# A change to a kernel

A Trainium2 kernel in Tile. Each change is traced through the code before it is run; then its result is given, and at the end why.

## The inputs

From the reference program:

~~~python
D_MODEL = 1024
BATCH = 1
SEQ = 1024
DEPTH = 1
HEAD_DIM = 64
RET_HEADS = 8
ATTN_HEADS = 8
ATTN_KV_HEADS = 2
ATTN_GROUP = ATTN_HEADS // ATTN_KV_HEADS
RET_WIDTH = RET_HEADS * HEAD_DIM
ATTN_WIDTH = ATTN_HEADS * HEAD_DIM
KV_WIDTH = ATTN_KV_HEADS * HEAD_DIM
MIX_WIDTH = RET_WIDTH + ATTN_WIDTH
IN_PROJ_WIDTH = 4 * RET_WIDTH + ATTN_WIDTH + 2 * KV_WIDTH
CHUNK = 128
WINDOW = 128
BLOCK = 128
PLE_DIM = 256
FFN_HIDDEN = ((8 * D_MODEL + 767) // 768) * 256
ALPHA = (2.0 * DEPTH) ** 0.25
BETA = (8.0 * DEPTH) ** -0.25
LN_EPS = 1e-5
GN_EPS = 1e-5
NEG_INF = -1e30
kernel_name = "hybrid_retention_swa_deepnorm_encoder"
_drawn_inputs = setup_inputs
def setup_inputs(seed: int = 0) -> dict:
    key = jax.random.key(seed)
    ks = jax.random.split(key, 18)
    nrm = lambda k, shape, scale: jax.random.normal(k, shape, jnp.float32) * scale
    base_log2 = -5.0 - jnp.arange(RET_HEADS, dtype=jnp.float32)
    return {
        "x": nrm(ks[0], (BATCH, SEQ, D_MODEL), 1.0),
        "p": nrm(ks[1], (DEPTH, BATCH, SEQ, PLE_DIM), 1.0),
        "w_in": nrm(ks[2], (DEPTH, D_MODEL, IN_PROJ_WIDTH), D_MODEL ** -0.5),
        "ret_decay_fwd": base_log2[None] + nrm(ks[3], (DEPTH, RET_HEADS), 0.1),
        "ret_decay_bwd": base_log2[None] + nrm(ks[4], (DEPTH, RET_HEADS), 0.1),
        "ret_gn_gain": 1.0 + nrm(ks[5], (DEPTH, RET_WIDTH), 0.02),
        "attn_sink": nrm(ks[6], (DEPTH, ATTN_HEADS), 0.5),
        "w_out": nrm(ks[7], (DEPTH, MIX_WIDTH, D_MODEL), BETA * MIX_WIDTH ** -0.5),
        "ln1_gain": 1.0 + nrm(ks[8], (DEPTH, D_MODEL), 0.02),
        "ln1_bias": nrm(ks[9], (DEPTH, D_MODEL), 0.02),
        "w_ffn_gate": nrm(ks[10], (DEPTH, D_MODEL, FFN_HIDDEN), D_MODEL ** -0.5),
        "w_ffn_up": nrm(ks[11], (DEPTH, D_MODEL, FFN_HIDDEN), D_MODEL ** -0.5),
        "w_ffn_down": nrm(ks[12], (DEPTH, FFN_HIDDEN, D_MODEL), BETA * FFN_HIDDEN ** -0.5),
        "w_ple_proj": nrm(ks[13], (DEPTH, PLE_DIM, D_MODEL), BETA * PLE_DIM ** -0.5),
        "w_ple_gate": nrm(ks[14], (DEPTH, D_MODEL, D_MODEL), D_MODEL ** -0.5),
        "ln2_gain": 1.0 + nrm(ks[15], (DEPTH, D_MODEL), 0.02),
        "ln2_bias": nrm(ks[16], (DEPTH, D_MODEL), 0.02),
    }
def setup_inputs(seed=0):
    import zlib
    import numpy as np
    out = dict(_drawn_inputs(seed))
    spreads = {}
    factors = {'ret_gn_gain': 8.0,
     'attn_sink': 8.0,
     'ln1_gain': 2.96,
     'ln1_bias': 2.809,
     'ln2_gain': 2.864,
     'ln2_bias': 2.858}
    for name, (base, spread) in spreads.items():
        noise = np.random.default_rng([zlib.crc32(name.encode()), seed]).standard_normal(out[name].shape)
        drawn = base * np.exp(spread * noise) if base else spread * noise
        out[name] = __import__('jax').numpy.asarray(drawn.astype(out[name].dtype))
    for name, factor in factors.items():
        out[name] = (out[name] * factor).astype(out[name].dtype)
    return out
~~~

## The kernel

This version passes the check below. Parts that the changes do not touch are left out, as marked.

~~~python
import concourse.bass as bass
import concourse.tile as tile
from concourse import mybir
F32 = mybir.dt.float32
F32R = mybir.dt.float32r
AF = mybir.ActivationFunctionType
ALU = mybir.AluOpType
AX = mybir.AxisListType
PSUM = bass.MemoryType.PSUM
P = 128
S = 1024
D = 1024
KT = D // P
NT = S // P
HF = 512
NPAIR = 4
HID = 2816
NHID = HID // P
# ... lines 19 to 28 left out
C_W = 902
C_MF, C_MB = 902, 1030
def layer(tc, xT, xn, w_first, w_mt, w_rv, w_out, w_pg, w_pe, pT, w_gu, w_dn,
          consts, dec_b, dec_c, sink, gng, lnp, out):
    nc = tc.nc
    act, dve, pool, pe, sp = nc.scalar, nc.vector, nc.gpsimd, nc.tensor, nc.sync
# ... lines 35 to 37 left out
    cp = ent(tc.tile_pool(name="cp", bufs=1))
    ps = ent(tc.tile_pool(name="ps", bufs=2, space=PSUM))
    cstack = ent(contextlib.ExitStack())
    big = cstack.enter_context(tc.tile_pool(name="big", bufs=1))
    wp = cstack.enter_context(tc.tile_pool(name="wp", bufs=4))
    uid = [0]
    def nm(s):
        uid[0] += 1
        return f"{s}{uid[0]}"
    def bank(tag, shape=(P, HF)):
        tag = ROLE[tag]
        return ps.tile(list(shape), F32, tag=tag, bufs=NB[tag], name=nm("b" + tag))
    NB = {"mm": 2, "s": 2, "t": 2, "o": 2}
    ROLE = {t: t for t in NB}
    def split(raw, hi, lo):
        act.activation(hi, raw, AF.Copy)
        dve.tensor_tensor(lo, raw, hi.bitcast(F32), ALU.subtract)
    recent = [None]
    def mm3(o, lh, ll, rh, rl, start, stop):
        pe.matmul(o, lh, rh, start=start, stop=False)
        pe.matmul(o, lh, rl, start=False, stop=False)
# ... lines 59 to 63 left out
    last = {}
    def cmm(key, *args, **kw):
        ins = pe.matmul(*args, **kw)
        if key in last:
            tc.add_manual_dep(ins.ins, last[key], mybir.DependencyInfo(
                mybir.DependencyClass.NoSync, mybir.DependencyReason.DATA), reason="accumulation order")
        last[key] = ins.ins.name
    def rawt(w):
        return wp.tile([P, w], F32, tag="raw", bufs=2, name=nm("raw"))
# ... lines 73 to 88 left out
    def a_tile(shape, name, tag=None, dt=F32):
        turnA[0] += tag is None
        return big.tile(list(shape), dt, tag=tag or f"A{turnA[0] % 2}", bufs=4, name=nm(name))
    def big16(shape=(P, 2, 2, S)):
        return big.tile(list(shape), F32R, tag="H", bufs=4, name=nm("H"))
    bp = cstack.enter_context(contextlib.ExitStack())
    bpool = bp.enter_context(tc.tile_pool(name="bp", bufs=1))
    def bt(shape, tag, bufs=None, dt=F32):
# ... lines 97 to 100 left out
    for _ in range(WARM):
# ... lines 102 to 110 left out
        for kt in range(KT):
# ... lines 112 to 144 left out
    cst = cp.tile([P, C_W], F32, name="cst")
# ... lines 146 to 220 left out
    later, side, ticks = [], [], [0]
    def take(k):
        for _ in range(min(k, len(queue))):
# ... lines 224 to 229 left out
    def mtile(idx, evac):
        hold = {}
        def load():
            hold["w"] = unit2(w_mt[idx])
# ... lines 234 to 243 left out
    def enqueue(tiles):
        def both(f, g):
            f()
            g()
        for f in tiles[0][0]:
            f()
        for n, (_, steps) in enumerate(tiles):
# ... lines 251 to 255 left out
    spare = [bt([P, S], "states")]
# ... lines 257 to 265 left out
    def proj_rv():
        wr = []
        def load(kt):
            r = rawt(HF)
            sp.dma_start(r, w_rv[kt])
            t = a_tile([P, 2, HF], "A", "A1" if kt < 4 else "A0", F32R) if kt < 6 else \
                bt([P, 2, HF], ("pt", "qq")[kt - 6], dt=F32R)
            split(r, t[:, 0, :], t[:, 1, :])
            wr.append(t)
# ... lines 275 to 307 left out
    class Retention:
# ... lines 309 to 356 left out
        def scores(self, hh):
            pt = self.pt[hh] = bt([P, 2, 4, P], "pt")
            dq = self.dq[hh]
            bb = [bank("s", (P, 4, P)) for _ in range(2)]
# ... lines 361 to 408 left out
    class Attention:
# ... lines 410 to 412 left out
        def scores(self, n):
# ... lines 414 to 418 left out
            lo, hi = span(n)
# ... lines 420 to 441 left out
        def turn(self, n):
            assert n in self.ready
            lo, hi = span(n)
# ... lines 445 to 452 left out
        def values(self, n):
            hh, j = divmod(n, 4)
            lo, hi = span(n)
# ... lines 456 to 465 left out
    dr = ent(tc.tile_pool(name="dr", bufs=1, space=bass.MemoryType.DRAM))
# ... lines 467 to 470 left out
    def put(x, o, dst):
        behind(act.activation(o[:, 0, :], x, AF.Copy))
        behind(dve.tensor_tensor(o[:, 1, :], x, o[:, 0, :].bitcast(F32), ALU.subtract))
        sp.dma_start(dst, o.bitcast(F32))
    def presplit_small(n, o, start):
        hold = []
        def load():
            r = rawt(2 * HF)
            hold.append(r)
            if n < 2:
                for j in range(4):
                    sp.dma_start(r[:, j * 2 * P:(j + 1) * 2 * P], pT[4 * n + j])
            else:
                sp.dma_start(r, w_pe[n - 2])
# ... lines 485 to 487 left out
    def presplit_out(kt, ops, start, gap, raws=()):
        hold = []
        def load():
            for j in range(2):
                r = raws[j] if j < len(raws) else rawt(2 * HF)
                sp.dma_start(r, w_out[kt + 4 * j])
                hold.extend([r[:, :HF], r[:, HF:]])
# ... lines 495 to 502 left out
    def presplit_gate():
        first, other = ([a_tile([P, 2, HF], "pre", t) for _ in range(2)] for t in ("A1", "A0"))
        ops = [a_tile([P, 2, HF], "pro", "A1", F32R) for _ in range(2)]
        n = [0]
        def load(k):
            for j in range(2):
                sp.dma_start((other if k == 1 else first)[j], w_pg[j, k])
        def steps(k):
            raw = other if k == 1 else first
            (a11, a21), (a12, a22) = ([raw[j][:, i, :] for i in range(2)] for j in range(2))
            def s(p, x, *sums):
                def f():
                    for a in sums:
                        behind(dve.tensor_tensor(*a))
                    put(x, ops[n[0] % 2], pgd[p - 1, k])
                    n[0] += 1
                return f
# ... lines 520 to 527 left out
        at = [2 + 3.4 * k for k in range(12)] + [55 + 2.5 * k for k in range(2)] + [60 + 2.2 * k for k in range(7)] + \
            [75 + 2.3 * k for k in range(9)]
        return [(ticks[0] + t, f) for t, f in zip(at, k0 + k1 + k2 + k3, strict=True)]
    def pair_of(f, g):
        def both():
            f()
            g()
        return both
    ys = [None] * 8
    def ytile(k):
        if ys[k] is None:
            ys[k] = a_tile([P, S], "y", "A0" if k < 4 else "A1")
        return ys[k]
    def project(i):
        hold = {}
        def get(k):
            if k not in hold:
                if k == 0:
                    hold[k] = bt([P, S], "rk", 2)
                elif k == 1:
                    hold[k] = [None, None]
                else:
                    hold[k] = [bt([P, S], "aq", 3, F32R) if (i, j) != (1, 0) else spare[1] for j in range(2)]
                if len(hold) == 3:
                    pairs.append((hold[0], hold[1], hold[2]))
            return hold[k]
        def rq_half(h):
            get(1)[h] = bt([P, 2, HF], f"rq{h}")
            return get(1)[h]
        return [mtile(3 * i - 2, lambda b, h: ev_rk(b, get(0), h)),
                mtile(3 * i - 1, lambda b, h: ev_rq(b, rq_half(h))),
                mtile(3 * i, lambda b, h: ev_aq(b, get(2), h, i))]
# ... lines 560 to 567 left out
    def run(steps, total):
        shares = steps.count(None)
        done = n = 0
        for f in steps:
            if f is None:
# ... lines 573 to 578 left out
    with tc.manual_schedule(engines={mybir.EngineType.PE}):
        enqueue([mtile(0, ev_av), proj_rv(), *project(1), *project(2), *project(3), gate(0), gate(1), gate(2), gate(3)])
        spare.append(bt([P, S], "aq", 3, F32R))
        twin = lambda t: t.rearrange("p (a b) -> p a b", a=2)
        ops = [twin(spare[1]), a_tile([P, 2, HF], "pro", "A0", F32R)]
        side.extend(presplit_out(0, ops, 17.5, 4))
        side.extend(presplit_out(1, ops, 44, 4, spare[:1]))
# ... lines 586 to 591 left out
        assert not side and not later
        y0 = ytile(0)
        side.extend(presplit_gate())
# ... lines 595 to 597 left out
        Q, X = (lambda q: (r.scores, q)), (lambda q: (r.turn, q))
        Y, E = (lambda q: (r.out, q)), (lambda q: (r.evict, q))
        run([K(0), F, K(1), F, F, (r.kv,), Q(0), F, (r.scan,), F, F, F, Y(0), E(0), Q(1),
             F, M(0), (decay_q, 1), F, (decay_k, 1, 0), Y(1), X(0), E(1), (decay_k, 1, 1), F, F], 48)
        V = []
        for i in range(1, NPAIR):
            assert i == 1 or not side, len(side)
# ... lines 605 to 607 left out
            if i == 2:
                late = [ytile(6), ytile(7)]
                op = twin(late[1].bitcast(F32R))
                side.extend(presplit_out(2, [op], 2, 3.5, late[:1]))
                side.extend(presplit_small(0, op, 30) + presplit_small(1, op, 38))
            elif i == 3:
                op = twin(bt([P, S], "aq", 3, F32R))
                side.extend(presplit_out(3, [op], 4, 3.5, [bt([P, S], "rk", 2)]))
                side.extend(presplit_small(2, op, 32) + presplit_small(3, op, 40))
            G = [(f, i + 1, *x) for f, x in ((decay_q, ()), (decay_k, (0,)), (decay_k, (1,)))] if i + 1 < NPAIR else \
                [(lambda: None,)] * 3
            run([*V, K(0), M1, F, K(1), sco(0), F, (r.kv,), Q(0), F, sco(1), X1, F, trn(0), sco(2), (r.scan,), F, trn(1),
                 sco(3), F, val(0), val(1), F, trn(2), sco(4), F, trn(3), sco(5), F,
                 Y(0), E(0), val(2), val(3), Q(1), F, G[0], trn(4), sco(6), M(0), F, G[1], trn(5), sco(7), F,
# ... lines 622 to 625 left out
    cpool = cstack.enter_context(tc.tile_pool(name="cpool", bufs=1, reuse_waits="tile"))
    def ct(shape, tag, bufs=None, dt=F32):
        return cpool.tile(list(shape), dt, tag=tag, bufs=bufs, name=nm(tag))
    ROLE.update(mm="t", t="mm")
# ... lines 630 to 632 left out
    ytmp = [ct([P, HF], "sg", 2) for _ in range(2)]
    def mm3c(o, lh, ll, rh, rl, start, stop):
        pe.matmul(o, lh, rh, start=start, stop=False, skip_group_check=True)
        pe.matmul(o, lh, rl, start=False, stop=False, skip_group_check=True)
        pe.matmul(o, ll, rh, start=False, stop=stop, skip_group_check=True)
    nstream = [0]
    fetched = []
    def stream(src):
        nstream[0] += 1
        t = wp.tile([P, 2, HF], F32R, tag="w", bufs=4, name=nm("w")) if nstream[0] % 2 else ct([P, 2, HF], "u", 4, F32R)
        sp.dma_start(t.bitcast(F32), src)
        fetched.append(t)
    def operands(k):
        return [fetched.pop(0) for _ in range(k)]
    sets = {"a": ("mm", "mm", "s", "s"), "b": ("t", "t", "o", "o")}
    def four(k):
        return [bank(t) for t in sets[k]]
    def product(p, banks, first, stat, side=(), outer=False):
        w = operands(4)
        for kt in range(4 if outer else 0):
# ... lines 653 to 655 left out
            if kt < len(side):
                side[kt]()
        for k in range(0 if outer else 4):
# ... lines 659 to 661 left out
            if k < len(side):
                side[k]()
# ... lines 664 to 667 left out
        for kt in range(4):
            stream(wod[p - 1, kt])
    def big_op():
        return big16((P, 2, 4, HF))
    def halfop(t, kt, x):
        split(x, t[:, 0, kt, :], t[:, 1, kt, :])
    out_w(1)
    out_w(2)
    a11, a12, s1o, s2o = (big_op() for _ in range(4))
    yx = [r[:, i, :] for r in (ct([P, 2, HF], "ln", 2) for _ in range(2)) for i in range(2)]
    for kt in range(4):
        halfop(a11, kt, A(1, 1, kt))
    for kt in range(4):
        halfop(a12, kt, A(1, 2, kt))
    for kt in range(4):
        dve.tensor_tensor(yx[kt], A(2, 1, kt), A(2, 2, kt), ALU.subtract)
        halfop(s1o, kt, yx[kt])
        dve.tensor_tensor(yx[kt], yx[kt], A(1, 1, kt), ALU.subtract)
        halfop(s2o, kt, yx[kt])
    s4o, s3o, a22 = (ct([P, 2, 4, HF], t, dt=F32R) for t in ("h0a", "h2", "h3"))
    for kt in range(4):
# ... lines 689 to 691 left out
    for kt in range(4):
        dve.tensor_tensor(ytmp[kt % 2], A(1, 1, kt), A(2, 1, kt), ALU.subtract)
        halfop(s3o, kt, ytmp[kt % 2])
    accs = [None] * NT
    stts = [ct([P, 16], "stt", 8) for _ in range(NT)]
    def half(t, h):
        return accs[t][:, halves[h]]
    def load_x(t):
        accs[t] = a_tile([P, D], "acc")
        for h in range(2):
            sp.dma_start(half(t, h), xn[t, h])
# ... lines 703 to 706 left out
    def halfsum(t, h):
        act.activation(ct([P, HF], "sg", 2), half(t, h), AF.Copy, accum_out=stts[t][:, h:h + 1])
    def ln1_stats(t):
        stt = stts[t]
        dve.tensor_scalar(stt[:, 12:13], stt[:, 0:1], stt[:, 1:2], -1.0 / D, ALU.add, ALU.mult)
        for h in range(2):
            act.activation(ct([P, HF], "sg", 2), half(t, h), AF.Square, bias=stt[:, 12:13], accum_out=stt[:, 2 + h:3 + h])
    def ln1_var(t):
# ... lines 715 to 717 left out
        pool.tensor_tensor(stt[:, 15:16], stt[:, 14:15], cst[:, C_MH:C_MH + 1], ALU.pow)
# ... lines 719 to 736 left out
    def load_ln(k):
        r = []
        for j in range(2):
            g = ct([P, D], "ln", 2)
            sp.dma_start(g, lnp[2 * k + j].partition_broadcast(P))
            r.append(g)
        return r
    HB = {}
    def hslot(i, j):
        HB[i, j] = ct([P, 2, 4, HF], ("h0a", "h0b", "h2", "h3")[2 * j + i], dt=F32R)
    def to_hT(t, tags="to"):
        tt = slice((t % 4) * P, (t % 4 + 1) * P)
        for q in range(2):
            hh = HB[q, t // 4]
            tb = bank(tags[q], (P, 4, P))
# ... lines 752 to 754 left out
            act.activation(hh[:, 0, :, tt], tb, AF.Copy)
            dve.tensor_tensor(hh[:, 1, :, tt], tb, hh[:, 0, :, tt].bitcast(F32), ALU.subtract)
    def times_alpha(t):
        act.activation(accs[t], accs[t], AF.Copy, scale=ALPHA)
    X = four("a")
    product(1, X, True, a11)
    part = ct([P, 8, HF], "h0b")
    s1, nu = [part[:, k, :] for k in range(4)], [part[:, 4 + k, :] for k in range(4)]
    for k in range(4):
        act.activation(s1[k], X[k], AF.Copy)
    out_w(6)
    product(2, X, False, a12)
    c11 = [r[:, i * HF:(i + 1) * HF] for r in (rawt(2 * HF), rawt(2 * HF)) for i in range(2)]
    for k in range(4):
        act.activation(c11[k], X[k], AF.Copy)
# ... lines 770 to 772 left out
    Z = four("b")
    product(6, Z, True, s2o)
    for k in range(4):
        dve.scalar_tensor_tensor(nu[k], Z[k], -1.0, s1[k], ALU.mult, ALU.subtract)
    for k in range(4):
        scaled_x(4 + k, 0, s1[k])
        scaled_x(4 + k, 1, s1[k], ALU.subtract)
# ... lines 780 to 782 left out
    X = four("a")
# ... lines 784 to 786 left out
    for k in range(4):
        scaled_x(k, 0, c11[k])
# ... lines 789 to 799 left out
    def side7(k):
        to_hT(k, ("mm", "s"))
        if k:
            halfsum(3 + k, 1)
        dve.tensor_tensor(half(4 + k, 1), half(4 + k, 1), Z[k], ALU.subtract)
        if k == 0:
            ln1_end(3)
        elif k == 1:
            ln1_scale(3)
    product(7, Z, False, s3o, [lambda k=k: side7(k) for k in range(4)])
    halfsum(7, 1)
    product(4, Z, False, a22)
    ln1_steps(range(4, NT), 0, Z, lambda t: times_alpha(t - 4))
# ... lines 813 to 815 left out
    ad = dr.tile([NHID // 2, 4, P, 2, HF], F32, name="ad")
    TT = {}
    arena8 = big16((P, 8, 2, HF // 2)).bitcast(F32).rearrange("p a b c -> p a (b c)")
    def t_sums():
        for n in (1, 2, 3):
            TT[n] = big16((P, 2, 4, HF))
        hi = lambda i, j, c: HB[i, j][:, 0, c, :].bitcast(F32)
        lo = lambda i, j, c: HB[i, j][:, 1, c, :].bitcast(F32)
        hold = {}
        def both(x, left, right, c):
            dve.tensor_tensor(x, hi(*left, c), hi(*right, c), ALU.subtract)
            dve.tensor_tensor(x, x, lo(*left, c), ALU.add)
            dve.tensor_tensor(x, x, lo(*right, c), ALU.subtract)
        def less(x, left, c):
            dve.tensor_tensor(x, hi(*left, c), x, ALU.subtract)
            dve.tensor_tensor(x, x, lo(*left, c), ALU.add)
        def put(n, x, c):
            split(x, TT[n][:, 0, c, :], TT[n][:, 1, c, :])
        def span(q):
            return slice(2 * q, 2 * q + 2)
        def sums(n, q):
            c = span(q)
            if n == 1:
                hold[q] = ct([P, 2, HF], "ln", 2)
            x = hold[q] if n != 3 else arena8[:, c, :]
            if n == 3:
                both(x, (1, 1), (0, 1), c)
            elif n == 1:
                both(x, (0, 1), (0, 0), c)
            else:
                less(x, (1, 1) if n == 2 else (1, 0), c)
        def parts(n, q):
            if n == 4 and q == 0:
                TT[4] = ct([P, 2, 4, HF], "h2", dt=F32R)
            put(n, hold[q] if n != 3 else arena8[:, span(q), :], span(q))
        return [lambda f=f, n=n: [f(n, q) for q in range(2)] for n in (1, 2, 3, 4) for f in (sums, parts)]
    def gate_w(p, kts=range(4)):
        for kt in kts:
            stream(pgd[p - 1, kt])
    def load_p(t):
        pt = ct([P, 2, 2 * P], "p", 2, F32R)
        sp.dma_start(pt.bitcast(F32), ptd[t // 2][:, :, (t % 2) * 2 * P:(t % 2 + 1) * 2 * P])
        return pt
    def embed(t, h, x, wpe, tag, pt):
        b2 = bank(tag)
# ... lines 861 to 863 left out
        sg = ct([P, HF], "sg", 2)
        act.activation(sg, x, AF.Sigmoid)
        dve.tensor_tensor(sg, sg, b2, ALU.mult)
        sl = slice(h * HF, (h + 1) * HF)
        dve.tensor_tensor(accs[t][:, sl], accs[t][:, sl], sg, ALU.add)
        zstores.append(lambda: sp.dma_start(zd[t][:, sl], accs[t][:, sl]))
    zstores = []
    def store_z(upto):
        while len(zstores) > upto:
            zstores.pop(0)()
    def add4(out_, left, right):
        for k in range(4):
            dve.tensor_tensor(out_[k], left[k], right[k], ALU.add)
    X = four("a")
# ... lines 878 to 886 left out
    s1 = [r[:, i * HF:(i + 1) * HF] for r in (rawt(2 * HF), rawt(2 * HF)) for i in range(2)]
    for k in range(4):
        act.activation(s1[k], X[k], AF.Copy)
# ... lines 890 to 902 left out
        for kt in range(4):
# ... lines 904 to 909 left out
    first_tile(3)
    for k in range(2, 4):
        steps[k]()
    gate_w(6)
    Z = four("b")
    product(5, Z, True, TT[1], steps[4:6], True)
    store_z(0)
    gate_w(7)
    pt = {t: load_p(t) for t in range(2)}
    Y = four("a")
    product(6, Y, True, TT[2], steps[6:8])
    es3.close()
    gate_w(4)
    u2 = [arena8[:, 4 + k, :] for k in range(4)]
    add4(u2, s1, Y)
    product(7, Y, False, TT[3])
    gate_w(3)
    c22 = [arena8[:, k, :] for k in range(4)]
    add4(c22, s1, Y)
    add4(c22, c22, Z)
    for h in (1, 0):
        for q in range(2):
            stream(ped[h, q])
# ... lines 933 to 978 stand in the diff
                sp.dma_start(r, w_gu[2 * self.n + i, m])
                for j in range(2):
# ... lines 981 to 993 stand in the diff
            src = {1: lambda: a(0, 0), 2: lambda: a(0, 1), 4: lambda: a(1, 1), 5: lambda: s[1], 6: lambda: s[0],
# ... lines 995 to 1004 stand in the diff
                dve.tensor_tensor(fsum[1], fsum[0], x[:, :Q], ALU.subtract)
                dve.tensor_tensor(fsum[2], x[:, :Q], y[:, :Q], ALU.subtract)
            def whole():
                t = take_op()
                split(xy()[0], t[:, 0, :], t[:, 1, :])
                f.update({1: (t, 0), 2: (t, Q)})
            def put(q, src, beside=None):
                t, h = (f[beside][0], 1) if beside else (take_op(), 0)
                c = slice(h * Q, (h + 1) * Q)
                split(src, t[:, 0, c], t[:, 1, c])
                f[q] = t, h * Q
            def last():
                x, y = xy()
# ... lines 1018 to 1068 stand in the diff
                mm3c(b, w[:, 0, c], w[:, 1, c], r[:, 0, kt, :], r[:, 1, kt, :], first and kt == 0, kt == 3)
            free_op(w)
        def finish(self, name, m):
            c = self.ev[name]
            if m == 0:
                act.activation(c[:, 0, :], c[:, 0, :], AF.Silu)
            else:
# ... lines 1076 to 1093 stand in the diff
            elif p == 2:
                add("c11", "s1", X)
# ... lines 1096 to 1121 stand in the diff
    def g_unit(n, p, m, k):
# ... lines 1123 to 1152 stand in the diff
    wpe = [operands(2) for h in (1, 0)][::-1]
    n = 0
    for k, upto in enumerate((2, 4, 8, 12)):
        c = slice(k * P, (k + 1) * P)
        for kt in range(4):
            mm3c(Z[k], HB[1, 1][:, 0, kt, c], HB[1, 1][:, 1, kt, c], w3[kt][:, 0, :], w3[kt][:, 1, :], False, kt == 3)
        dve.tensor_tensor(u2[k], u2[k], Z[k], ALU.add)
        for t, h, tag in LASTS[n:upto]:
            embed(t, h, (s1 + c22 if h else [None] * 4 + u2)[t], wpe[h], tag, pt[t])
            n += 1
            if max(pt) < 7 and all(x[0] != t for x in LASTS[n:]):
                pt[max(pt) + 1] = load_p(max(pt) + 1)
            store_z(2)
        for m, i in ([], [(0, 0)], [(1, 0), (0, 1), (1, 1)], [])[k]:
            pairs2[0].load(m, (i,))
    store_z(0)
    es1.close()
    SEG = [list(range(0, 5)), list(range(5, NP))]
    AIN = {1: (3, 1), 2: (1, 1), 3: (1, 0), 4: (0, 1), 5: (2, 0), 6: (0, 0), 7: (3, 0)}
    rings = {"op": [], "a": [], "chain": [], "b": []}
    turn = {k: 0 for k in rings}
    def slot(ring):
        r = rings[ring]
        turn[ring] += 1
        return r[(turn[ring] - 1) % len(r)]
    def arena(ring, t, n):
        rings[ring] += [t[:, k] for k in range(n)]
    def arenas_a():
        arena("a", rawt(2 * HF).rearrange("p (a b) -> p a b", a=2), 2)
        arena("a", rawt(2 * HF).rearrange("p (a b) -> p a b", a=2), 2)
        for _ in range(2):
            arena("a", ct([P, 2, HF], "ln", 2), 2)
    def op_arena(t, n=4):
        arena("op", t, n)
    def b_w(n, i, j):
        return w_dn[2 * n + 2 - i][:, (j - 1) * HF:j * HF]
    blk, dops = {}, {}
    def bload(key, ring, n, i, j):
        t = blk[key] = slot(ring)
        sp.dma_start(t, b_w(n, i, j))
# ... lines 1193 to 1195 left out
    def dload(p, n):
        c, m = AIN[p]
        t = blk["A", p, n] = slot("a")
        sp.dma_start(t, ad[n, c, :, m, :])
        if p == 1:
            bload(("T", n), "chain", n, 1, 1)
        elif p == 2:
            bload(("B", p, n), "b", n, 2, 1)
        elif p == 3:
            bload(("B", p, n), "b", n, 2, 2)
        elif p == 7:
            badd(bload(("B", p, n), "b", n, 1, 2), n, 2, 2)
        elif p == 5:
            badd(blk["T", n], n, 1, 2)
        elif p == 6:
            badd(blk["T", n], n, 2, 2)
        elif p == 4:
            badd(blk["T", n], n, 2, 1)
    def dprep(p, n):
        ops = []
        for x in (blk["A", p, n], blk["T", n] if p in (1, 5, 6, 4) else blk["B", p, n]):
            t = slot("op")
            split(x, t[:, 0, :], t[:, 1, :])
            ops.append(t)
        dops[p, n] = ops
# ... lines 1221 to 1227 left out
    accd, R, later = [], [], []
    def load_acc():
        accd.append(a_tile([P, D], "acc"))
        sp.dma_start(accd[-1], zd[len(accd) - 1])
    def pop():
        for f in later.pop(0):
            f()
    def half(t, h):
        return accd[t][:, hs[h]]
    def addto(t, h, b, op=ALU.add, done=False):
# ... lines 1238 to 1243 left out
        elif done:
            act.activation(ct([P, HF], "sg", 2), half(t, h), AF.Copy, accum_out=stts[t][:, h:h + 1])
# ... lines 1246 to 1249 left out
    def squares(t):
        stt = stts[t]
        for h in range(2):
            act.activation(ct([P, HF], "sg", 2), half(t, h), AF.Square, bias=stt[:, 12:13], accum_out=stt[:, 2 + h:3 + h])
# ... lines 1254 to 1261 left out
    def rstd(t):
# ... lines 1263 to 1266 left out
        pool.tensor_tensor(stt[:, 15:16], stt[:, 14:15], cst[:, C_MH:C_MH + 1], ALU.pow)
# ... lines 1268 to 1271 left out
    def scale(t):
        for h in range(2):
            x = half(t, h)
            dve.scalar_tensor_tensor(x, x, stts[t][:, 15:16], ln2[1][:, hs[h]], ALU.mult, ALU.add)
            sp.dma_start(out[t][:, hs[h]], x)
# ... lines 1277 to 1303 left out
    GRP = {1: 0, 2: 0, 5: 1, 3: 1, 6: 2, 7: 2, 4: 2}
    def dpost(p, s, t):
        last = s == len(SEG) - 1
        b = dbank[s, GRP[p]][t]
        if p == 1:
            if s == 0:
                if t % 2 == 0:
                    R.append([wp.tile([P, 2, HF], F32, tag="w", bufs=4, name=nm("R")) for _ in range(2)])
                act.activation(R[t // 2][0][:, t % 2], b, AF.Copy)
            else:
                r, n = (x[:, t % 2] for x in R[t // 2])
                dve.tensor_tensor(r, r, b, ALU.add)
                act.activation(n, r, AF.Copy, scale=-1.0)
                for tt, h, x in ((t, 0, r), (t + 4, 1, n), (t, 1, n)):
                    later.append([lambda o=half(tt, h), x=x: pool.dma_start(o, x, accum_op=ALU.add)])
        elif p == 2:
            addto(t + 4, 0, b, done=last)
        elif p == 5:
            addto(t, 1, b)
        elif p == 6:
            addto(t + 4, 1, b, ALU.subtract)
        elif p == 3:
            addto(t + 4, 1, b, done=last)
            if last:
# ... lines 1328 to 1330 left out
            if last and t == 3:
                f, m, w = ([x[i] for x in map(ln2_steps, range(4, NT))] for i in range(3))
                q = [None] + [lambda u=u: squares(u) for u in range(5, NT)]
                later.extend([[], [q[1], f[0]], [m[0], q[2], f[1]], [w[0], m[1], q[3], f[2]], [w[1], m[2], f[3]], [m[3]],
                              [w[2], w[3]]])
                later[-1].extend(lambda u=u: sp.dma_start(out[u], accd[u]) for u in range(4, NT))
        elif p == 7:
            addto(t, 1, b, ALU.subtract, done=last)
# ... lines 1339 to 1342 left out
    dsets = (("s", "t"), ("o", "mm"))
    dunits = []
    def d_units(p, s):
        k, first, grp, last = (s, GRP[p]), p in (1, 5, 6), SEG[s], (p, s) == seq[-1]
        def mm(n):
            if first and n == grp[0]:
                tg = dsets[which[k]]
                dbank[k] = [bank(tg[t // 2]) for t in range(4)]
            if (p, s) == seq[-2]:
# ... lines 1352 to 1355 left out
                elif n != grp[-2]:
                    dmm(p, n, k, range(4), False, False)
            elif not last:
                dmm(p, n, k, range(4), first and n == grp[0], n == grp[-1])
            elif n == grp[-1]:
# ... lines 1361 to 1363 left out
                while later:
                    pop()
                tail(products)
        def post(n):
            if n == grp[-1] and not last:
                for t in range(4):
                    dpost(p, s, t)
        for n in grp:
            dunits.append((lambda n=n: dload(p, n), lambda n=n: dprep(p, n), lambda n=n: mm(n), lambda n=n: post(n)))
    for p, s in seq:
        d_units(p, s)
    NG, ND = len(gunits), len(dunits)
    ln2 = []
    done = [0, 0]
    def ahead(what, upto):
        while done[what] < min(upto, len(dunits)):
            dunits[done[what]][what]()
            done[what] += 1
    items = [(u, *x) for u, g in enumerate(gunits) for x in g[0]]
    debt = [0.0]
    def ahead_g(k, upto):
        units = [g[3] for g in gunits] + [2.72]
        room = units[k + 1] - gunits[k][4] - debt[0] if k >= 0 else 100.0
        while items and items[0][0] < upto and items[0][1] <= len(oslots) and (items[0][2] <= room or items[0][0] <= k + 1):
            room -= items[0][2]
            items.pop(0)[3]()
        debt[0] = max(0.0, -room)
    def load_ln2():
        for j in range(2):
            g = ct([P, D], "u", 4)
            sp.dma_start(g, lnp[2 + j].partition_broadcast(P))
            ln2.append(g)
    def d_step(k):
        dunits[k][2]()
        dunits[k][3]()
        if later and k < ND - 13:
            pop()
        while stores and stores[0][0] <= NG + k:
            stores.pop(0)[1]()
        pa = min(10, 5 + k // 3)
        ahead(0, k + 1 + pa + 4)
        ahead(1, k + 1 + pa)
        if later and ND - 13 <= k < ND - 6:
            pop()
        if k in (2, 3, 4, 5, 8, 9, 10, 11):
            load_acc()
        if k == ND - 24:
            load_ln2()
    ET = mybir.EngineType
    with tc.manual_schedule(engines={ET.PE, ET.DVE, ET.Activation, ET.Pool, ET.SP}):
# ... lines 1414 to 1446 stand in the diff
        for k in range(ND):
            d_step(k)
    es.close()
def const_table():
    import numpy as np
    c = np.zeros((P, C_MB + P), np.float32)
    s = np.arange(P, dtype=np.float32)[:, None]
    k = np.arange(P, dtype=np.float32)[None, :]
    c[:, C_ID:C_ID + P] = np.eye(P)
    c[:, C_DP:C_DP + P] = np.maximum(k - s, 0)
    c[:, C_DN:C_DN + P] = np.maximum(s - k, 0)
    c[:, C_MF:C_MF + P] = k >= s
    c[:, C_MB:C_MB + P] = k <= s
    c[:, C_BD:C_BD + 2] = np.arange(2)[None, :] == (s // 64)
    c[:, C_QD:C_QD + P] = np.where(s < 64, k + 1, P - k)
    d = np.abs(np.arange(NKT, dtype=np.float32)[None, :] - P - s)
    c[:, C_BASE:C_BASE + NKT] = np.where(d <= P, -d, np.float32(-1e33))
    c[:, C_KF] = P - 1 - s[:, 0]
    c[:, C_KB] = s[:, 0]
    c[:, C_MH] = -0.5
    c[:, C_TWO] = 2.0
    return c
def kernel(**inputs):
# ... lines 1470 to 1472 left out
    a = {k: np.asarray(v) for k, v in inputs.items()}
# ... lines 1474 to 1484 left out
    for i in range(4):
        rows.append(wo[i * P:(i + 1) * P])
        rows.append(np.concatenate([wo[512 + 64 * i:576 + 64 * i], wo[768 + 64 * i:832 + 64 * i]], axis=0))
# ... lines 1488 to 1515 left out
    for k, v in arrays.items():
# ... lines 1517 to 1524 left out
~~~

## The check

Each version is built for the chip and then run in the instruction-level simulator with its race detector on. The run must end, and the outputs must be finite and agree with the reference within bounds. A version can fail by a data race, a semaphore race, a deadlock, NaN or inf, wrong values, a read of memory that it has not written, or a refusal by the build. The simulator fills memory that was never written with NaN and refuses most reads of bytes that still belong to an earlier tile. Tile gives a tile its slot at its first write; tiles of one tag take their slots in the order in which the code first writes them, while other ready work may be reordered; a deadlock over slots is found when the kernel is built.

## Change 1, to the kernel above

~~~diff
--- before.py
+++ after.py
@@ -933,46 +933,46 @@
     product(4, Y, False, TT[4], outer=True)
     add4(s1, s1, Y)
     RIGHT = {1: HB[0, 0], 2: HB[1, 0], 3: HB[1, 1], 4: TT[4], 5: TT[1], 6: TT[2], 7: TT[3]}
-    sarena = arena8
     ptags = ("mm", "s", "t", "o")
     Q = HF // 2
-    FINE = ((1, 6, 5), (7, 2), (4, 3))
-    FROM = 2
-    evs, nev = [], [0]
+    FINE = ((1, 5, 2), (6,), (7,), (4, 3))
+    FROM = {2: 2, 4: 3}
     oslots = []
-    fright, fsum = {}, []
-    def pair_tile():
-        nev[0] += 1
-        return evs[(nev[0] - 1) % len(evs)]
+    frights, fsum = {}, []
+    TAGS = {0: "t", 1: "o", 2: "mm", 4: "s"}
+    homes, sums2 = {}, []
+    def next_homes():
+        h = dict(homes)
+        homes.update(s1=h["spare"], c11=h["u3"], u2=h["c11"], u3=h["c22"], c22=h["s1"], spare=h["u2"])
+        homes.update(c21=homes["s1"], c12=homes["u2"])
     def take_op():
         return oslots.pop(0)
     def free_op(t):
         oslots.append(t)
-    def fine_right(R):
-        x = cst[:, 0:HF].rearrange("p (k c) -> p k c", k=2)
+    def fine_right(p, places):
+        R = RIGHT[p]
         def blk(i, j, part):
             return R[:, part, 2 * i:2 * i + 2, j * Q:(j + 1) * Q]
-        def both(left, right):
-            dve.tensor_tensor(x, blk(*left, 0).bitcast(F32), blk(*right, 0).bitcast(F32), ALU.subtract)
-            dve.tensor_tensor(x, x, blk(*left, 1).bitcast(F32), ALU.add)
-            dve.tensor_tensor(x, x, blk(*right, 1).bitcast(F32), ALU.subtract)
-        def less(left):
-            dve.tensor_tensor(x, blk(*left, 0).bitcast(F32), x, ALU.subtract)
-            dve.tensor_tensor(x, x, blk(*left, 1).bitcast(F32), ALU.add)
-        for q, (i, j) in {1: (0, 0), 2: (1, 0), 3: (1, 1)}.items():
-            fright[q] = blk(i, j, 0), blk(i, j, 1)
-        other = a_tile([P, 2, 2, Q], "fine", dt=F32R)
-        fright[7] = other[:, 0], other[:, 1]
-        fright[5] = tuple(ct([P, 2, Q], "sg", 2, F32R) for _ in range(2))
-        fright[6] = tuple(ct([P, 2, Q], "p", 2, F32R) for _ in range(2))
-        fright[4] = blk(0, 1, 0), blk(0, 1, 1)
-        return [lambda: (both((1, 1), (0, 1)), split(x, *fright[7])), lambda: (both((0, 1), (0, 0)), split(x, *fright[5])),
-                lambda: (less((1, 1)), split(x, *fright[6])), lambda: (less((1, 0)), split(x, *fright[4]))]
+        f = frights[p] = {q: (blk(*ij, 0), blk(*ij, 1)) for q, ij in {1: (0, 0), 2: (1, 0), 3: (1, 1)}.items()}
+        f.update(zip((7, 5, 6), places))
+        f[4] = blk(0, 1, 0), blk(0, 1, 1)
+        def make(q, left, right):
+            x = fsum[3]
+            for kt in range(2):
+                (lh, ll), (rh, rl) = ([v[:, kt, :].bitcast(F32) for v in side] for side in (left, right))
+                dve.tensor_tensor(x, lh, rh, ALU.subtract)
+                dve.tensor_tensor(x, x, ll, ALU.add)
+                dve.tensor_tensor(x, x, rl, ALU.subtract)
+                split(x, *(v[:, kt, :] for v in f[q]))
+        b = lambda i, j: (blk(i, j, 0), blk(i, j, 1))
+        return [lambda: make(7, b(1, 1), b(0, 1)), lambda: make(5, b(0, 1), b(0, 0)),
+                lambda: make(6, b(1, 1), f[5]), lambda: make(4, b(1, 0), f[6])]
     stores = []
     class Pair:
         def __init__(self, n):
             self.n = n
-            self.raw, self.ops, self.bank, self.ev, self.s, self.fine = {}, {}, {}, {}, {}, {}
+            self.raw, self.ops, self.bank, self.ev, self.s, self.fb = {}, {}, {}, {}, {}, {}
+            self.fine = {2: {}, 4: {}}
         def load(self, m, part=(0, 1)):
             for i in part:
                 r = rawt(2 * HF) if i == 0 else ct([P, D], "ln", 2)
@@ -981,13 +981,13 @@
                     self.raw[m, i, j] = r[:, j * HF:(j + 1) * HF]
         def sums(self, p, m):
             a = lambda i, j: self.raw[m, i, j]
-            s = self.s.setdefault(m, [sarena[:, 4 * m + k, :] for k in range(4)])
+            s = self.s.setdefault(m, [sums2[m][:, 0, :], sums2[m][:, 1, :], a(1, 0), sums2[m][:, 0, :]])
             if p == 6:
                 dve.tensor_tensor(s[1], a(1, 0), a(1, 1), ALU.add)
                 dve.tensor_tensor(s[0], s[1], a(0, 0), ALU.subtract)
             else:
-                dve.tensor_tensor(s[2], a(0, 0), a(1, 0), ALU.subtract)
-                dve.tensor_tensor(s[3], a(0, 1), s[0], ALU.subtract)
+                dve.tensor_tensor(a(1, 0), a(0, 0), a(1, 0), ALU.subtract)
+                dve.tensor_tensor(s[0], a(0, 1), s[0], ALU.subtract)
         def prep(self, p, m):
             a = lambda i, j: self.raw[m, i, j]
             s = self.s.get(m)
@@ -995,10 +995,10 @@
                    7: lambda: s[2], 3: lambda: s[3]}[p]()
             t = self.ops[p, m] = take_op()
             split(src, t[:, 0, :], t[:, 1, :])
-        def prep_fine(self, part):
-            f = self.fine
+        def prep_fine(self, p, part):
+            f = self.fine[p]
             def xy():
-                return [self.raw[m, 0, 1] for m in range(2)]
+                return [self.raw[m, p == 4, 1] for m in range(2)]
             def sums():
                 x, y = xy()
                 dve.tensor_tensor(fsum[0], y[:, :Q], y[:, Q:], ALU.add)
@@ -1018,51 +1018,44 @@
                 dve.tensor_tensor(fsum[3], x[:, Q:], fsum[1], ALU.subtract)
                 put(4, y[:, Q:])
                 put(3, fsum[3], 4)
-            return [[(0, 1.1, sums), (1, 0.62, whole), (1, 0.36, lambda: put(6, fsum[1])), (1, 0.36, lambda: put(5, fsum[0]))],
-                    [(0, 0.36, lambda: put(7, fsum[2], 5))], [(1, 1.1, last)]][part]
-        def mm_fine(self, part):
+                if p == 4 and self.n + 1 < NP:
+                    for m in range(2):
+                        pairs2[self.n + 1].load(m, (1,))
+            return [[(0, 1.1, sums), (1, 0.62, whole), (1, 0.36, lambda: put(5, fsum[0]))],
+                    [(1, 0.36, lambda: put(6, fsum[1]))],
+                    [(0, 0.36, lambda: put(7, fsum[2], 6))], [(1, 1.1, last)]][part]
+        def mm_fine(self, p, part):
             if part == 0:
-                self.fb = [bank(ptags[(3 * self.n + 1) % 4]) for _ in range(2)]
+                self.fb[p] = [bank(TAGS[1 if p == 2 else 4]) for _ in range(2)]
             for q in FINE[part]:
-                t, c0 = self.fine[q]
-                i, j = {1: (0, 0), 2: (0, 0), 6: (0, 1), 7: (0, 1), 5: (1, 0), 3: (1, 0), 4: (1, 1)}[q]
-                o = self.fb[i][:, j * Q:(j + 1) * Q]
-                hi, lo = fright[q]
+                t, c0 = self.fine[p][q]
+                i, j = {1: (0, 0), 6: (0, 0), 7: (0, 0), 4: (0, 0), 2: (0, 1), 5: (1, 0), 3: (1, 0)}[q]
+                o = self.fb[p][i][:, j * Q:(j + 1) * Q]
+                hi, lo = frights[p][q]
                 for kt in range(2):
                     c = slice(c0 + kt * P, c0 + (kt + 1) * P)
                     mm3c(o, t[:, 0, c], t[:, 1, c], hi[:, kt, :], lo[:, kt, :], q in (1, 5) and kt == 0, kt == 1)
-            for q in ((6,), (7, 2), (4,))[part]:
-                free_op(self.fine[q][0])
-        def post_fine(self, part):
+            for q in ((2, 5), (), (7,), (4,))[part]:
+                free_op(self.fine[p][q][0])
+        def post_fine(self, p, part):
             ev = self.ev
             if part == 0:
-                ev["c11"] = pair_tile()
-            o, v = ev["c11"], ev["s1"]
+                ev[{2: "c11", 4: "c21"}[p]] = homes[{2: "c11", 4: "c21"}[p]]
+            o, v = (ev["c11"], ev["s1"]) if p == 2 else (ev["c21"], ev["u3"])
             (c11, c12), (c21, c22) = ([o[:, m, j * Q:(j + 1) * Q] for j in range(2)] for m in range(2))
-            (bx, by), (bz, bw) = ([b[:, j * Q:(j + 1) * Q] for j in range(2)] for b in self.fb)
-            low = o[:, 1, :].rearrange("p (j c) -> p j c", j=2)
-            def add(out_, x, y):
-                dve.tensor_tensor(out_, x, y, ALU.add)
-            def twice(b):
-                return b.unsqueeze(1).to_broadcast([P, 2, Q])
-            if part == 0:
-                add(c12, v[:, 0, Q:], bx)
-                add(low, v[:, 1, :].rearrange("p (j c) -> p j c", j=2), twice(bx))
-                add(c12, c12, by)
-            elif part == 1:
-                add(low, low, twice(by))
-                add(c22, c22, bz)
-                add(c11, v[:, 0, :Q], bx)
-            else:
-                add(c12, c12, bz)
-                add(c21, c21, bw)
-                self.finish("c11", 0)
-                self.finish("c11", 1)
+            (v11, v12), (v21, v22) = ([v[:, m, j * Q:(j + 1) * Q] for j in range(2)] for m in range(2))
+            (ba, bb), bz = [self.fb[p][0][:, j * Q:(j + 1) * Q] for j in range(2)], self.fb[p][1][:, :Q]
+            for out_, x, b in (((c11, v11, ba), (c11, c11, bb)), ((c12, v12, ba),), ((c22, v22, ba), (c22, c22, bz)),
+                               ((c21, v21, ba), (c12, c12, bz)))[part]:
+                dve.tensor_tensor(out_, x, b, ALU.add)
+            if part == 3:
+                for m in range(2):
+                    self.finish("c11" if p == 2 else "c21", m)
         def mm(self, p, m):
             g = {1: 0, 6: 0, 7: 0, 4: 0, 2: 1, 5: 2, 3: 2}[p]
             first = p in (1, 2, 5)
             if first:
-                self.bank[g, m] = bank(ptags[(3 * self.n + g + (2 if g == 1 and self.n == 0 else 0)) % 4])
+                self.bank[g, m] = bank(TAGS[g])
             b, w, r = self.bank[g, m], self.ops[p, m], RIGHT[p]
             for kt in range(4):
                 c = slice(kt * P, (kt + 1) * P)
@@ -1076,18 +1069,29 @@
                 dve.tensor_tensor(c[:, 1, :], c[:, 0, :], c[:, 1, :], ALU.mult)
         def asum(self, dst, left, right, op):
             dve.tensor_tensor(self.ev[dst][:, 0, :], left, right, op)
+        def sums_down(self, k):
+            ev, wait = self.ev, 2 if self.n < NP - 1 else 4
+            a = lambda name: ev[name][:, 1, :]
+            s = lambda name: ev[name][:, 0, :]
+            self.asum("c21", a("c21"), a("c11"), ALU.subtract)
+            stores.append((k + wait, lambda: sp.dma_start(ad[self.n, 2, :, 0, :], s("c21"))))
+            self.asum("c11", s("c21"), a("c22"), ALU.subtract)
+            stores.append((k + wait, lambda: sp.dma_start(ad[self.n, 0], ev["c11"])))
+            self.asum("c22", a("c22"), a("c21"), ALU.subtract)
+            stores.append((k + wait, lambda: sp.dma_start(ad[self.n, 3], ev["c22"])))
         def post(self, p, m, k):
             ev, W, X, Z = self.ev, self.bank.get((0, m)), self.bank.get((1, m)), self.bank.get((2, m))
-            def get(name, over=None):
+            def get(name):
                 if m == 0:
-                    ev[name] = ev[over] if over else pair_tile()
+                    ev[name] = homes[name]
                 return ev[name][:, m, :]
-            def add(name, left, right, over=None):
-                dve.tensor_tensor(get(name, over), ev[left][:, m, :], right, ALU.add)
+            def add(name, left, right):
+                dve.tensor_tensor(get(name), ev[left][:, m, :], right, ALU.add)
             a = lambda name: ev[name][:, 1, :]
             s = lambda name: ev[name][:, 0, :]
-            wait = 2 if self.n < NP - 1 else 8
             if p == 1:
+                if m == 0:
+                    next_homes()
                 act.activation(get("s1"), W, AF.Copy)
             elif p == 6:
                 act.activation(get("u2"), W, AF.Copy)
@@ -1096,26 +1100,22 @@
                 self.finish("c11", m)
             elif p == 7:
                 act.activation(get("u3"), W, AF.Copy)
-                add("c22", "u3", Z, "u3")
+            elif p == 5:
+                add("c22", "u3", Z)
                 self.finish("c22", m)
             elif p == 4:
-                c = get("c21", "s1")
+                c = get("c21")
                 if m == 0:
                     act.activation(c, W, AF.Silu)
                 else:
                     dve.tensor_tensor(c, s("c21"), W, ALU.mult)
-                    self.asum("c21", a("c21"), a("c11"), ALU.subtract)
-                    stores.append((k + wait, lambda: sp.dma_start(ad[self.n, 2, :, 0, :], s("c21"))))
-                    self.asum("c11", s("c21"), a("c22"), ALU.subtract)
-                    stores.append((k + wait, lambda: sp.dma_start(ad[self.n, 0], ev["c11"])))
-                    self.asum("c22", a("c22"), a("c21"), ALU.subtract)
-                    stores.append((k + wait, lambda: sp.dma_start(ad[self.n, 3], ev["c22"])))
+                    self.sums_down(k)
             elif p == 3:
-                add("c12", "u2", Z, "u2")
+                add("c12", "u2", Z)
                 self.finish("c12", m)
                 if m:
                     self.asum("c12", a("c12"), s("c11"), ALU.add)
-                    stores.append((k + wait, lambda: sp.dma_start(ad[self.n, 1], ev["c12"])))
+                    stores.append((k + (2 if self.n < NP - 1 else 4), lambda: sp.dma_start(ad[self.n, 1], ev["c12"])))
     NP = NHID // 2
     gunits = []
     pairs2 = [Pair(n) for n in range(NP)]
@@ -1123,30 +1123,40 @@
         pr = pairs2[n]
         def sums():
             pr.sums(p, m)
-            if n + 1 < NP and p == 5:
-                pairs2[n + 1].load(m, (0,))
+            if n + 1 < NP and p == 7 and m:
+                for j in range(2):
+                    pairs2[n + 1].load(j, (0,))
         def prep():
             pr.prep(p, m)
             if n + 1 < NP and p == 4:
                 pairs2[n + 1].load(m, (1,))
         items = [(1, 0.62, prep)]
-        if p == 6:
+        if p in (6, 7):
             items.insert(0, (0, 1.24, sums))
-        elif p == 5:
-            items.append((0, 1.24, sums))
-        after = {2: (0.62, 1.24), 7: (0.62, 1.24), 4: (0, 2.5), 3: (0.62, 1.9)}.get(p, (0, 0))[m]
+        after = {2: (0.62, 1.24), 5: (0.62, 1.24), 4: (0, 2.5), 3: (0.62, 1.9)}.get(p, (0, 0))[m]
         return items, lambda: pr.mm(p, m), lambda: pr.post(p, m, k), 2.72, after
-    def f_unit(n, part):
+    def f_unit(n, p, part, k):
         pr = pairs2[n]
-        return pr.prep_fine(part), lambda: pr.mm_fine(part), lambda: pr.post_fine(part), (2.16, 1.44, 1.44)[part], 1.45
+        def post():
+            pr.post_fine(p, part)
+            if p == 4 and part == 3:
+                pr.sums_down(k)
+        after = (0.72, 0.36, 0.72, 1.4 if p == 2 else 3.2)[part]
+        return pr.prep_fine(p, part), lambda: pr.mm_fine(p, part), post, (2.16, 0.72, 0.72, 1.44)[part], after
+    def plan(n):
+        two = lambda p: [(p, 0), (p, 1)]
+        if n < FROM[2]:
+            return two(1) + two(2) + two(6) + two(7) + two(5) + two(4) + two(3)
+        f = [(2, None, j) for j in range(4)]
+        head = [(1, 0), (1, 1), f[0], (6, 0), f[1], (6, 1), f[2], (7, 0), f[3], (7, 1)]
+        if n < FROM[4]:
+            return head + two(5) + two(4) + two(3)
+        f = [(4, None, j) for j in range(4)]
+        return head + [f[0], (5, 0), f[1], (5, 1), f[2], (3, 0), f[3], (3, 1)]
     for n in range(NP):
-        for p in (1, 6, 5, 7, 4, 3) if n >= FROM else (1, 2, 6, 5, 7, 4, 3):
-            for m in range(2):
-                if n >= FROM and p == 6:
-                    gunits.append(f_unit(n, m))
-                gunits.append(g_unit(n, p, m, len(gunits)))
-            if n >= FROM and p == 6:
-                gunits.append(f_unit(n, 2))
+        for u in plan(n):
+            k = len(gunits)
+            gunits.append(f_unit(n, u[0], u[2], k) if u[1] is None else g_unit(n, *u, k))
     LASTS = [(0, 1, "mm"), (1, 1, "s"), (2, 1, "mm"), (3, 1, "s"), (4, 1, "mm"), (4, 0, "s"), (5, 1, "mm"), (5, 0, "s"),
              (6, 1, "mm"), (6, 0, "mm"), (7, 1, "s"), (7, 0, "s")]
     w3 = operands(4)
@@ -1414,33 +1424,39 @@
         for _ in range(4):
             oslots.append(wp.tile([P, 2, HF], F32R, tag="w", bufs=4, name=nm("w")))
             oslots.append(ct([P, 2, HF], "u", 4, F32R))
-        fine = fine_right(RIGHT[2])
-        evs.extend(a_tile([P, 2, HF], "ev") for _ in range(7))
+        sums2.extend(a_tile([P, 2, HF], "sums") for _ in range(2))
+        fa = big16((P, 4, 2, 2, Q))
+        halves4 = [(fa[:, k, 0], fa[:, k, 1]) for k in range(4)]
+        halves4 += [(ct([P, 2, Q], tag, 2, F32R), ct([P, 2, Q], tag, 2, F32R)) for tag in ("sg", "p")]
+        fine = fine_right(2, halves4[:3]) + fine_right(4, halves4[3:])
+        homes.update((name, a_tile([P, 2, HF], "ev")) for name in ("spare", "s1", "u2", "c11", "u3", "c22"))
         fsum.extend([cst[:, 0:Q], cst[:, Q:2 * Q], cst[:, 2 * Q:3 * Q], ct([P, Q], "fs", 1)])
+        FINE4 = [k for k, g in enumerate(gunits)].index(sum(len(plan(n)) for n in range(3)) - 2)
         ahead_g(-1, 4)
         for k in range(NG):
             gunits[k][1]()
             gunits[k][2]()
-            if k in (8, 11, 16, 19):
+            if k in (5, 8, 14, 18, 21, 24, 27) or k == FINE4:
                 fine.pop(0)()
-                debt[0] += 2.2
+                debt[0] += 2.6
             ahead_g(k, k + 1 + min(9, 4 + k))
             while stores and stores[0][0] <= k:
                 stores.pop(0)[1]()
             j = k + 1 - NG
             if j == -6:
+                while items:
+                    items.pop(0)[3]()
                 arenas_a()
                 op_arena(ct([P, 4, 2, HF], "h0a", dt=F32R))
-                op_arena(big16((P, 4, 2, HF)))
-                op_arena(big16((P, 4, 2, HF)))
                 arena("chain", ct([P, 8, HF], "h0b"), 8)
             if j == -4:
-                op_arena(big16((P, 4, 2, HF)))
-                arena("b", big.tile([P, 8, HF], F32, tag="H", bufs=4, name=nm("H")), 8)
+                for _ in range(3):
+                    op_arena(big16((P, 4, 2, HF)))
             if j >= -6:
                 ahead(0, j + 7)
             if j >= -4:
                 ahead(1, j + 5)
+        arena("b", big.tile([P, 8, HF], F32, tag="H", bufs=4, name=nm("H")), 8)
         arena("chain", ct([P, 8, HF], "h2"), 8)
         op_arena(ct([P, 4, 2, HF], "h3", dt=F32R), 4)
         rings["op"] += [ct([P, 2, HF], "u", 4, F32R) for _ in range(2)]
~~~

### Trace

1. Hunks in order.
   - `arena8` loses its `sarena` role. `FINE` and `FROM` get new values, and `TAGS` is new. Named `homes` replace the `evs` rotation, and `fine_right(p, places)` builds right operands for p=2 and p=4 with `fsum[3]` as scratch.
   - `sums` uses `sums2` tiles and overwrites `a(1, 0)`.
   - `prep_fine`, `mm_fine` and `post_fine` take p and four parts. Banks: g0 "t", g1 and fine 2 "o", g2 "mm", fine 4 "s".
   - `sums_down` is split out, and `post` moves the `c22` add to p=5.
   - `g_unit`, `f_unit` and `plan` give a new unit order and new load points.
   - The scheduled block has new A-tag tiles, `fa` in tag H, eight `fine` pops, a drain of `items`, three H op arenas at j=-4, and arena "b" after the loop.

2. Unit counts. `plan(0)` and `plan(1)` have 14 units, `plan(2)` has 10+6=16, and each later pair has 18. With NP=11, NG=44+8·18=188. `FINE4` is 44-2=42. The pops are seven listed values plus 42, eight in all, against 4+4 closures.

3. Are the right operands overwritten too early? The fourth p=2 closure writes `blk(0, 1)` of RIGHT[2] at k=18. The last whole p=2 units are 16 and 17. The first fine part is unit 30. The p=4 closures run at 21, 24, 27 and 42. Whole p=4 units of pair 2 are 40 and 41, and the first fine p=4 unit is 54. Each pop follows `gunits[k][1]()`, so both overwrites come after the last whole reader.

4. Values of `make`. 5 is b01-b00, 6 is b11-f5, 4 is b10-f6 and 7 is b11-b01. These are the old formulas, but f5 and f6 are read back as hi plus lo. All slices are `[P, Q]` at kt, and `fsum[3]` is `[P, Q]`. `fa` is 4·2·2·256·4=16384 bytes, an H slot exactly. The "sg" and "p" tiles are 2 KiB, as before.

5. Products in PSUM. `FINE` part 0 runs 1, 5, 2. Product 1 starts bank 0 and clears its bits. Product 2 has start False on the right half, whose bits are clear, so it overwrites. Product 5 starts bank 1. Then 6, 7 and 4 add onto the left half of bank 0, and 3 adds onto 5. The posts read P1+P2; P1+P6; P1+P6+P7 plus P5; then P1+P6+P7+P4, and P5+P3 into c12. These match the coarse recurrences. The Trainium skill's PSUM page states that a matmul without `first_mm` adds where the bit is set and overwrites where it is clear, and that matmuls run in program order. Each DVE add has one PSUM operand.

6. Left operands. p=2 reads `raw[m, 0, 1]`, p=4 reads `raw[m, 1, 1]`. `s[0]` is consumed by prep 6 before sums 7 rewrites it as `s[3]`, since items run in unit order. `a(1, 0)` becomes the source of 7. Products 5 and 3 read `sums2[m]` rows 1 and 0 before the next pair's sums 6.

7. Are raw tiles replaced while still needed? Part-0 loads come in the sums of (7,1), index 9, after fine p=2's `last` at index 8. Part-1 loads follow prep 4 per m, or both follow `last` for fine p=4. Every reader of the old tile is earlier in program order, and the p=4 load is guarded by `self.n + 1 < NP`.

8. Operand slots. A fine set takes `whole`, 5, 6 and 4 (four tiles), and 7 and 3 go beside. Frees are (2,5), none, (7), (4): four. `oslots` holds 8. At k=181 the drain needs f1, (5,1), (3,0), f3 and (3,1), five takes at most, so no pop from an empty list.

9. Homes. With s1=S, c11=C, u2=U, u3=T, c22=W, spare=V, the next pair has s1=V, c11=T, u2=C, u3=W, c22=S, spare=U. Does a write precede a delayed store? `sums_down` at index 16 stores at the next pair's index 0, and c12 at index 1. C is rewritten at index 3, W at 7, S at 11. V was stored a pair earlier. T's last read is fine p=4 part 3. For 14-unit pairs the stores still fall by index 1. `u3` survives until part 3 because c22 has its own home, and `s1` is free before c21 reuses it. c12's use of `s("c11")` at index 17 follows `sums_down` at 16.

10. PSUM tags. Two banks per tag: "t" holds g0 for two m, "o" one fine set, "mm" g2, "s" fine 4. Each new pair's allocation follows the old banks' last posts.

11. Slots, as a possible deadlock under the manual order. `sums2` and `homes` make 2+6=8 A tiles, as before (1+7). H: `arena8` is dead after the `LASTS` loop, so `fa` can take its slot. At j=-4 (k=183) the three op arenas need TT[5], TT[6] and TT[7]'s tiles; (5,1) is unit 183, already issued, and 6 and 7 end at 175 and 179. `fa` is read until fine 4's last units, and "b" comes after the loop. `h0a` and `h0b` at k=181: last reads are unit 171 and unit 178. Raw and "ln" are free because the drain emptied `items`.

12. Is ring "b" empty when used? During the loop `ahead(0, j + 7)` loads D units 0..6, the first five being seq[0]; "b" is used directly by p=2, 3 and 7. `seq` is not printed. Printed limits narrow it: D unit 9 posts when only accd[0..4] exist, so p=2, 3 or 6 as second entry would index accd[5]; p=1 of segment 1 would need accd[7] at its post at 10. p=5 fits, and it calls `badd(blk["T", n], n, 1, 2)`. The body of `badd` is left out, so a "b" slot inside it is not excluded by a printed line; no failure follows from the printed ones.

13. Late stores. Last-pair stores fall at 190 and 191, D steps 2 and 3, before `load_acc` in each step and earlier than the old wait of 8; the first acc tile can take a finished `sums2` slot.

14. Weighing. No printed line gives a fault. The riskiest new access is the in-place rewrite of RIGHT[4]'s block at k=42, closed by `plan(2)` placing (4,1) at 41. Remaining doubt is the unseen D order with the late "b" ring, and rounding from the extra level on p=4. The forecast is that it passes.

Verdict before the run: it passes the check (chance of passing: 77 in 100).

### Result

The version passed the check. It also gave the right result on a Trainium2 chip.

## Why change 1 passed

A near version deadlocked:

~~~text
DeadlockException: Deadlock detected!
Tile acc975_8824 (needed by I-8825, InstDMACopy from kernel.py::1243) is waiting for a slot of tag 'A1' of pool 'big' (bufs=4); all of that tag's slots are held by acc969_8770, ev824_5331, ev826_5333, ev828_5335.
If the tiles on a line above must be live at the same time, raise bufs= for their tag or give some of them another tag.
  line 1540, in kernel: with tile.TileContext(nc) as tc:
~~~

From that version to this one (the hunks that bear on the fault; 7 others are left out):

~~~diff
--- before.py
+++ after.py
@@ -1073,5 +1071,5 @@
             dve.tensor_tensor(self.ev[dst][:, 0, :], left, right, op)
         def sums_down(self, k):
-            ev, wait = self.ev, 2 if self.n < NP - 1 else 8
+            ev, wait = self.ev, 2 if self.n < NP - 1 else 4
             a = lambda name: ev[name][:, 1, :]
             s = lambda name: ev[name][:, 0, :]
@@ -1118,5 +1116,5 @@
                 if m:
                     self.asum("c12", a("c12"), s("c11"), ALU.add)
-                    stores.append((k + (2 if self.n < NP - 1 else 8), lambda: sp.dma_start(ad[self.n, 1], ev["c12"])))
+                    stores.append((k + (2 if self.n < NP - 1 else 4), lambda: sp.dma_start(ad[self.n, 1], ev["c12"])))
     NP = NHID // 2
     gunits = []
~~~

The place most easily broken is the hand-over of the A slots from the last gate pair to `acc`. All engines are under `manual_schedule`, so an `acc` load on SP that is written before the store releasing its slot waits for ever.

Eleven `next_homes` calls put the first, third and fifth `ev` tiles under `c12`, `c11` and `c22`. They share one A tag, which matches the message's `ev824`, `ev826`, `ev828` in 'A1'.

The near version's `plan` is not printed. With this version's 18-unit last pair, `sums_down` runs at NG-2 and `wait` 8 gives NG+6, D step 6; with a 16-unit last pair it would be NG+5. `c12` falls at NG+7 in both cases. `load_acc` runs at D steps 2, 3, 4 and 5 on alternating tags. `acc969` took the one free A1 slot, and `acc975` found three `ev` tiles whose stores came later. That is step 4 if the A tiles are made in this version's order: the fifth `ev` tile is A1 and the sixth A0, so the loads at steps 2 and 4 ask for A1, and all three stores come after step 4.

In this version NG=188. `sums_down` runs at 186, and `wait = ... else 4` gives 190=NG+2; `c12` gives NG+3. `d_step` writes the due `stores` before `load_acc`, so the `c11` and `c22` stores precede every `acc` load, and the `c12` store precedes the second A1 load, at step 4.

The rule, a slot being freed only after its holder's last access has finished, is inferred from the message and the code.

The trace in hindsight. Step 13 decided it: stores at 190 and 191, D steps 2 and 3, before `load_acc`. It did not work out which homes share a tag, and step 14 named another place as the riskiest.

Step 11 is false in "TT[5], TT[6] and TT[7]'s tiles": `RIGHT` maps 5, 6, 7 to `TT[1]`, `TT[2]`, `TT[3]`. Its unit numbers 183, 175 and 179 recount correctly.

Step 12 rests on the left-out `seq` and `badd`. The pass settles its late "b" ring doubt for the build, and settles the rounding doubt within the check's bounds. The chip run also gave the right result.

To carry over. When delayed stores release tiles whose slots later loads need under a manual schedule, compute each store's step and each load's step per tag, following any rotation of tile names, and check that the store is written first.
